# A change to a kernel

A Trainium2 kernel in raw Bass. Each change is traced through the code before it is run; then its result is given, and at the end why.

## The inputs

From the reference program:

~~~python
D_MODEL = 1024
BATCH = 1
SEQ = 256
DEPTH = 2
D_FF = 2816
CHUNK = 128
A_GROUPS = 8
A_GROUP_DIM = 128
A_WIDTH = A_GROUPS * A_GROUP_DIM
B_HEAD_DIM = 64
B_WIDTH = D_MODEL
B_HEADS = B_WIDTH // B_HEAD_DIM
DECAY_LORA = 64
AAA_LORA = 64
MV_LORA = 32
GATE_WIDTH = 2 * D_MODEL
SHIFT_WIDTH_FIRST = 3 * B_WIDTH + DECAY_LORA + AAA_LORA
SHIFT_WIDTH_REST = SHIFT_WIDTH_FIRST + MV_LORA
IN_WIDTH_FIRST = GATE_WIDTH + 2 * A_WIDTH + SHIFT_WIDTH_FIRST
IN_WIDTH_REST = GATE_WIDTH + 2 * A_WIDTH + SHIFT_WIDTH_REST
NORM_EPS = 1e-6
LN_EPS = 1e-5
GN_EPS = 64e-5
_first_inputs = first_inputs
_narrow_inputs = first_inputs
N_MIXERS = 2
HEAD_DIM = 64
FOX_HEADS = D_MODEL // HEAD_DIM
DIL_HEADS = D_MODEL // HEAD_DIM
DIL_CONFIGS = ((128, 1), (512, 4), (2048, 16))
N_DIL_GROUPS = len(DIL_CONFIGS)
ROPE_THETA = 500000.0
ROPE_DIM = HEAD_DIM // 4
Q_BLOCK = 128
EPS = 1e-6
MACARON_WEIGHT = 0.5
N_SUBLAYERS = 3
N_FOX_LAYERS = (DEPTH + 1) // 2
N_DIL_LAYERS = DEPTH // 2
def setup_inputs(seed=0):
    out = dict(first_inputs(seed))
    for name, value in second_inputs(seed + 1).items():
        if name != "x":
            out[name + "_2"] = value
    return out
def setup_inputs(seed=0):
    import zlib
    import numpy as np
    out = dict(_drawn_inputs(seed))
    spreads = {}
    factors = {'mod_b_2': 8.0,
     'norm_g_2': 8.0,
     'fox_b_f_2': 2.909,
     'fox_q_g_2': 8.0,
     'fox_k_g_2': 8.0,
     'dil_q_g_2': 8.0,
     'dil_k_g_2': 8.0}
    for name, (base, spread) in spreads.items():
        noise = np.random.default_rng([zlib.crc32(name.encode()), seed]).standard_normal(out[name].shape)
        drawn = base * np.exp(spread * noise) if base else spread * noise
        out[name] = __import__('jax').numpy.asarray(drawn.astype(out[name].dtype))
    for name, factor in factors.items():
        out[name] = (out[name] * factor).astype(out[name].dtype)
    return out
~~~

## The kernel

This version passes the check below. Parts that the changes do not touch are left out, as marked.

~~~python
import numpy as np
import concourse.bass as bass
from concourse import mybir
F32 = mybir.dt.float32
F32R = mybir.dt.float32r
I32 = mybir.dt.int32
I8 = mybir.dt.int8
ALU = mybir.AluOpType
ACT = mybir.ActivationFunctionType
AX = mybir.AxisListType
P = 128
T = 256
D = 1024
DT = D // P
FF = 2816
FT = FF // P
HEADS = 16
HD = 64
CH = 128
NCH = T // CH
TPU = 16
HALF = TPU // 2
DOWN_UNITS = FT * DT // TPU
FFN_UNITS = FT + DOWN_UNITS
NORM_EPS = 1e-6
LN_EPS = 1e-5
GN_EPS = 64e-5
# ... lines 28 to 34 stand in the diff
AHEAD = 3
# ... lines 36 to 38 left out
    for _name, _n in (("ffn1_norm", 8), ("mix_norm", 8), ("ffn2_norm", 8), ("ln_g", 8), ("ln_b", 8),
                      ("mu", 26), ("a0", 8), ("v0", 8), ("k_k", 8), ("k_a", 8), ("r_k", 8),
                      ("gn_g", 8), ("gn_b", 8)):
        COL[_name, _l] = _at
        _at += _n
for _name, _n in (("final_norm", 8), ("norm_g", 48), ("fox_g", 2), ("dil_g", 6), ("inv_freq", 1)):
    COL[_name] = _at
    _at += _n
# ... lines 47 to 72 stand in the diff
    ends = [(2 * FT * e - 1) // HALF + 1 if e else 0 for e in (d, d + 1)]
    return range(*ends)
class Plan:
# ... lines 76 to 78 left out
        self.emptied = {"act": 0, "dve": 0}
# ... lines 80 to 85 left out
    def use(self, key, engine, at_once=True):
        self.uses[key] = (len(self.order), engine)
        self.order.append(key)
        if at_once:
            self.fill(key)
            self.empty(key)
    def empty(self, key):
        engine = self.uses[key][1]
# ... lines 94 to 100 left out
    def load_units(self, count=1):
        for _ in range(count):
            n = sum(kind == "unit" for kind, _ in self.items)
            self.item_of["unit", n] = len(self.items)
            self.items.append(("unit", n))
    def load_mod(self):
        self.item_of["mod", self.mods] = len(self.items)
        self.items.append(("mod", self.mods))
        self.mods += 1
def make_plan():
    p = Plan()
    def ffn(i):
# ... lines 113 to 123 stand in the diff
        p.stream(("mix", l), 37)
# ... lines 125 to 144 left out
        for s in range(4):
            p.use(("bonus", l, s), "dve")
        for s in range(4):
# ... lines 148 to 156 stand in the diff
                p.use(("y", l, c), "act", at_once=False)
            if a == "y":
                p.fill(("y", l, c))
                p.empty(("y", l, c))
# ... lines 161 to 169 stand in the diff
            if b and i == GATE_STEPS[0]:
# ... lines 171 to 190 left out
    for l in range(2):
# ... lines 192 to 209 left out
        p.stream(("out", 2 + l), 4)
# ... lines 211 to 236 stand in the diff
def ffn_norm(i):
    return (0, 2, 3, 5, 7, 9, 10, 12)[i]
PLAN = make_plan()
def build_program(nc, src, out):
    sem = {}
    def signal(name):
        sem[name] = nc.alloc_semaphore(name)
        return sem[name]
    at = [nc.sbuf_base + (-nc.sbuf_base) % 64]
    def place(name, shape, dt=F32, where=None):
        size = int(np.prod(shape[1:])) * (1 if dt == I8 else 4)
        size += -size % 32
        if where is None:
            where = at[0]
            at[0] += size
        return nc.alloc_sbuf_tensor_at(name, list(shape), dt, offset=where)
# ... lines 253 to 255 left out
    h = place("h_split", [P, 2, DT, T], F32R)
    pieces_at = at[0]
# ... lines 258 to 264 stand in the diff
    gain2 = place("modulated_gain", [P, 6, DT])
    gate2 = place("residual_gate", [P, 6, DT])
# ... lines 267 to 271 left out
    def over(name, shape, kb, dt=F32):
        return place(name, shape, dt, where=arena + int(kb * KB))
# ... lines 274 to 277 left out
    k_ = over("k", [P, DT, T], 8)
    v_ = over("v", [P, DT, T], 16)
    decay = over("decay", [P, NCH, D], 24)
    a_ = over("a", [P, DT, T], 32)
    kk = over("kk", [P, DT, T], 40)
    va = over("va", [P, DT, T], 48)
    u_ = over("u", [P, DT, T], 56)
    bonus = v_first
# ... lines 286 to 294 left out
    pair = over("pair", [P, 2, 2, T], 64)
# ... lines 296 to 311 stand in the diff
    yb_hi = over("yb_hi", [P, DT, T], 8, F32R)
# ... lines 313 to 319 stand in the diff
# ... lines 320 to 338 left out
    sv = nc.alloc_psum_tensor("solve_banks", [P, 5, 512], F32)
    def c_(name):
        a, n = CONST[name]
        return const[:, a:a + n]
    ident, mean_w, head_w, tri, mask = (c_(n) for n in ("ident", "mean", "head", "tri", "mask"))
    def col(name, i=0, l=None):
# ... lines 345 to 351 stand in the diff
# ... lines 352 to 356 left out
    lin_filled = signal("lin_filled")
    emptied = {"act": signal("emptied_by_act"), "dve": signal("emptied_by_dve")}
# ... lines 359 to 372 left out
    mod_summed = signal("mod_summed")
# ... lines 374 to 386 left out
    scaled = signal("scaled")
# ... lines 388 to 399 stand in the diff
# ... lines 400 to 493 left out
    def wait_filled(eng, key):
        eng.wait_ge(lin_filled, PLAN.filled[key])
        return lin[:, PLAN.uses[key][0] % 3, :]
    def wait_emptied(eng, key):
        _, engine, count = PLAN.uses[key]
        eng.wait_ge(emptied[engine], count)
# ... lines 500 to 512 left out
        l, sub = divmod(n - 7, 3)
# ... lines 514 to 524 left out
    with nc.Block() as block:
        @block.sync
        def _(sp):
# ... lines 528 to 577 left out
# ... lines 578 to 589 stand in the diff
            next_half = [0]
            def link(ins):
                steps[0] += 1
                ins.then_inc(act_step, 1)
                act.wait_ge(act_step, steps[0])
# ... lines 595 to 605 left out
            def square(key, in_):
# ... lines 607 to 611 left out
            def root(out_, in_):
# ... lines 613 to 640 left out
            def ffn(i):
                base = FFN_AT[i]
                norm(ffn_norm(i))
                for j in range(FT):
                    keep_ahead(base + 2 * j + 1)
                    bank = wait_filled(act, ("gu", i, j))
                    n = FT * i + j
                    if n >= 3:
                        wait_emptied(act, gu_key(n - 3))
                    nc.scalar.activation(silu[:, n % 3, :], bank[:, 0:T], ACT.Silu).then_inc(silu_ready, 1)
                    if j:
                        hidden_high(i, j - 1)
                hidden_high(i, FT - 1)
                for d in range(4):
                    halves = down_halves(d)
                    keep_ahead(base + 2 * FT + halves[1])
                    early_square(("down", i), d)
                    keep_ahead(base + 2 * FT + halves[-1])
# ... lines 659 to 773 left out
            def group_norm(stage, l, s):
                w = slice(2 * s, 2 * s + 2)
                if stage == "square":
                    wait_emptied(act, ("gmean", l, s))
                    nc.scalar.activation(k_[:, w, :], r_[:, w, :], ACT.Square).then_inc(group_squared, 1)
                elif stage == "root":
                    root(k_[:, w, :], k_[:, w, :])
                elif stage == "high":
                    act.wait_ge(yb_temp, 4 * l + s + 1)
                    nc.scalar.activation(yb_hi[:, w, :], r_[:, w, :], ACT.Copy).then_inc(yb_hi_ready, 1)
# ... lines 784 to 790 stand in the diff
                    if q:
                        act.wait_ge(scaled, q)
                    nc.scalar.activation(e_pos[:], cum, ACT.Exp)
                    nc.scalar.activation(e_neg[:], cum, ACT.Exp, scale=-1.0).then_inc(emptied["act"], 1)
                elif stage == "score0":
# ... lines 796 to 807 stand in the diff
            def attention(l):
# ... lines 809 to 816 left out
                half = base
# ... lines 818 to 890 left out
        def _(dve):
# ... lines 892 to 894 left out
            def link(ins):
                steps[0] += 1
                ins.then_inc(dve_step, 1)
                dve.wait_ge(dve_step, steps[0])
# ... lines 899 to 948 left out
            def mod_dot(m, t):
                item = PLAN.item_of["mod", m]
                n = 2 * m + t
                if t == 0:
                    dve.wait_ge(raw_loaded[item % RAW_SLOTS], 16 * (item // RAW_SLOTS + 1))
                w = raw[:, item % RAW_SLOTS, t * D:(t + 1) * D]
                V.tensor_tensor_reduce(out=w, in0=w, in1=c_rows[:], scale=1.0, scalar=mod[:, n:n + 1], op0=ALU.mult,
                                       op1=ALU.add, accum_out=mod[:, n:n + 1]).then_inc(mod_summed, 1)
# ... lines 957 to 961 left out
            def ffn(i):
                base = FFN_AT[i]
                norm(ffn_norm(i))
                for j in range(FT):
                    keep_ahead(base + 2 * j + 1)
                    n = FT * i + j
                    bank = wait_filled(dve, ("gu", i, j))
                    dve.wait_ge(silu_ready, n + 1)
                    if n >= 3:
# ... lines 971 to 977 stand in the diff
                        hidden_rest(i, j - 1)
                hidden_rest(i, FT - 1)
# ... lines 980 to 986 stand in the diff
                bank = pairs(wait_filled(dve, key))
                if factor is not None:
                    V.scalar_tensor_tensor(x[:, c:c + 2, :], bank, factor, x[:, c:c + 2, :], ALU.mult, ALU.add)\
                        .then_inc(emptied["dve"], 1)
                else:
                    V.scalar_tensor_tensor(x[:, c, :], bank[:, 0, :], gate2[:, which, c:c + 1], x[:, c, :],
                                           ALU.mult, ALU.add)
                    V.scalar_tensor_tensor(x[:, c + 1, :], bank[:, 1, :], gate2[:, which, c + 1:c + 2],
                                           x[:, c + 1, :], ALU.mult, ALU.add).then_inc(emptied["dve"], 1)
            def rwkv(l):
# ... lines 997 to 1066 left out
                for s in range(4):
                    roots[0] += 1
# ... lines 1069 to 1075 stand in the diff
                    bs = bs_b[:, 2 * s * CH:(2 * s + 2) * CH].rearrange("p (g t) -> p g t", g=2)
                    bank4 = bank.rearrange("p (g j t) -> p g j t", g=2, j=NCH)
# ... lines 1078 to 1080 left out
                    ins.then_inc(emptied["dve"], 1)
# ... lines 1082 to 1087 left out
                for s in range(4):
                    n = 4 * l + s
                    if s >= 2:
                        wait_filled(dve, ("bonus", l, s - 2))
                    for c in (2 * s, 2 * s + 1):
                        ins = V.scalar_tensor_tensor(pair[:, s % 2, c % 2, :], r_[:, c, :], col("r_k", c, l),
                                                     k_[:, c, :], ALU.mult, ALU.mult)
                    ins.then_inc(rk_ready, 1)
# ... lines 1096 to 1104 stand in the diff
                gates = base + 2 * 21
                solve("cum", l, 0)
                for c, i, a, b in SOLVE:
                    if a:
                        solve(a, l, c)
                    if b:
                        solve(b, l, c + 1)
# ... lines 1112 to 1120 stand in the diff
                        solve("cum", l, c + 2)
# ... lines 1122 to 1197 left out
            def bonus_of(l, s):
                bank = wait_filled(dve, ("bonus", l, s))
                w = slice(2 * s, 2 * s + 2)
                V.tensor_tensor(bonus[:, w, :], pairs(bank), v_[:, w, :], ALU.mult).then_inc(emptied["dve"], 1)
# ... lines 1202 to 1208 stand in the diff
                    if c >= 2:
# ... lines 1210 to 1256 stand in the diff
                        w = slice(64 * hh, 64 * hh + 64)
                        ins = V.tensor_scalar(s0[w, w], b4[w, 2 * P + 64 * hh:2 * P + 64 * hh + 64],
                                              state_scale[w, b:b + 1], None, ALU.mult)
                    ins.then_inc(rec_dve, 1)
                elif stage == "rhs1":
                    dve.wait_ge(rec_pe, 5 * q + 4)
# ... lines 1263 to 1269 stand in the diff
                norm(8 + 3 * l)
# ... lines 1271 to 1288 left out
                half = base
# ... lines 1290 to 1349 left out
                for hd in range(HEADS):
                    dve.wait_ge(probs_ready, HEADS * l + hd + 1)
                    lg = logits[hd % 2]
                    st = stat[:, hd % 2, :]
# ... lines 1354 to 1366 left out
            dve.wait_ge(consts_loaded, 64)
            dve.wait_ge(c_ready, 1)
            for l in range(2):
# ... lines 1370 to 1390 stand in the diff
            def bank_for(key):
                n = PLAN.uses[key][0]
                if n >= 3:
                    wait_emptied(pe, PLAN.order[n - 3])
                return lin[:, n % 3, :]
# ... lines 1396 to 1596 left out
                    two_tiles(proj + 8 + 2 * s, ("pb", l, s), (YB, YB))
# ... lines 1598 to 1613 left out
            def group_norm(stage, l, s):
                w = slice(2 * s, 2 * s + 2)
                if stage == "mean":
                    bank = bank_for(("gmean", l, s))
                    wait_emptied(pe, ("y", l, 2 * s + 1))
                    M(bank, head_w, r_[:, w, :], start=True, stop=True).then_inc(lin_filled, 1)
                elif stage == "var":
                    bank = bank_for(("gvar", l, s))
                    pe.wait_ge(group_squared, 4 * l + s + 1)
                    M(bank, head_w, k_[:, w, :], start=True, stop=True).then_inc(lin_filled, 1)
            def solve(stage, l, c):
                q, b = DT * l + c, c % 2
# ... lines 1626 to 1632 stand in the diff
                    for j in range(NCH):
                        ins = M(bank[:, j * (CH + 1):(j + 1) * (CH + 1)], decay[:, j, c * P:(c + 1) * P], tri,
# ... lines 1635 to 1703 stand in the diff
                        M(b4[:, 3 * P + 64 * hh:3 * P + 64 * hh + 64], akt(2 * hh + 1), v_tok(1, hh),
                          start=(hh == 0), stop=False, skip_group_check=True)
                    M(b4[:, 3 * P:4 * P], ar[:, b, 1, 0:CH], s0[:], start=False, stop=True, skip_group_check=True)\
                        .then_inc(rec_pe, 1)
# ... lines 1708 to 1714 stand in the diff
                    y = lin[:, PLAN.uses["y", l, c][0] % 3, :]
                    M(y[:, CH:2 * CH], s0[:], ar[:, b, 1, CH:2 * CH], start=True, stop=False, skip_group_check=True)
                    pe.wait_ge(rec_dve, 5 * q + 5)
                    for hh in range(2):
# ... lines 1719 to 1725 stand in the diff
# ... lines 1726 to 1728 left out
                half = base
                def finish_qk(g, c):
# ... lines 1731 to 1733 left out
                    M(bank, head_w, pieces[:, p % 2, :, :], start=True, stop=True).then_inc(lin_filled, 1)
# ... lines 1735 to 1825 left out
def constants():
    i = np.arange(P)
    const = np.zeros((P, NCONST), np.float32)
    def put(name, value):
        a, n = CONST[name]
        const[:, a:a + n] = value
    put("ident", np.eye(P))
    put("mean", 1.0 / D)
    put("head", i[:, None] // HD == i[None, :] // HD)
# ... lines 1835 to 1851 stand in the diff
# ... lines 1852 to 1884 left out
    def ffn(gate, up, w_down):
        stream.extend(units(zip(tiles(gate), tiles(up))))
        stream.extend(down(w_down))
# ... lines 1888 to 1892 left out
        pa, pb = tiles(a["w_proj_a"][l]), tiles(a["w_proj_b"][l])
# ... lines 1894 to 1919 left out
    def put(key, v):
        n = v.shape[-1] // P
        cols[:, COL[key]:COL[key] + n] = column(v)
# ... lines 1923 to 1963 left out
~~~

## The check

Each version is built for the chip and then run in the instruction-level simulator with its race detector on. The run must end, and the outputs must be finite and agree with the reference within bounds. A version can fail by a data race, a semaphore race, a deadlock, NaN or inf, wrong values, a read of memory that it has not written, or a refusal by the build. The simulator fills memory that was never written with NaN and refuses most reads of bytes that still belong to an earlier tile.

## Change 1, to the kernel above

~~~diff
--- before.py
+++ after.py
@@ -28,7 +28,8 @@
 DECAY_SCALE = float(np.exp(-0.5))
 NEG = -1e30
 GROUPS = 3
-LEVELS = (2, 4, 8, 16, 32, 64)
+SUB = CH // 2
+LEVELS = (1, 2, 4, 8, 16, 32)
 MOD_UNITS = 72
 RAW_SLOTS = 3
 SPLIT_SLOTS = 4
@@ -47,26 +48,27 @@
 NCOLS = _at
 CONST = {}
 _at = 0
-for _name, _n in (("ident", P), ("mean", P), ("head", P), ("tri", 129), ("mask", 2 * P), ("neg2", P), ("neg2t", P), ("one", 1), ("norm_eps", 1), ("ln_eps", 1)):
+for _name, _n in (("ident", P), ("mean", P), ("head", P), ("tri", 129), ("mask", 2 * P), ("ident_sub", SUB), ("norm_eps", 1), ("ln_eps", 1)):
     CONST[_name] = (_at, _n)
     _at += _n
 NCONST = _at
-FIRST_HALF = ("score0", "score1", "score2", "score3", "low", "z0", "p0", "t0", "z1", "p1", "t1", "z2", "p2", "t2")
-SECOND_HALF = ("z3", "p3", "t3", "z4", "p4", "t4", "z5", "p5", "rhs0", "u0", "st", "rhs1", "u1", "y")
-CUM_STEP = 11
+FIRST_HALF = ("score0", "score1", "seed", "z0", "p0", "z1", "p1", "z2", "p2", "z3", "p3")
+SECOND_HALF = ("z4", "p4", "zlast", "plast", "rhs0", "u0", "st", "rhs1", "u1", "y", None)
+CUM_STEP = 9
 MOD_FFN = 6
+MOD_NETWORKS = 7
 MOD_SPREAD = ((0,), (1,), ())
-MOD_DOTS = {2: (0, 0), 5: (0, 1), 9: (1, 0), 11: (1, 1)}
+MOD_DOTS = {2: 0, 5: 1}
 MOD_AT = {}
-GATE_STEPS = range(5, 10)
-GATE_TAKEN = 10
-SPLIT_STEPS = (6, 7)
-GROUP_STEPS = {0: "mean", 1: "square", 3: "var", 5: "invert0", 6: "invert1", 7: "root", 8: "scale", 9: "affine",
-               10: "bonus", 11: "high", 12: "rest"}
+GATE_STEPS = range(3, 9)
+GATE_TAKEN = 9
+SPLIT_STEPS = (4, 7)
+GROUP_STEPS = ({2: "mean", 4: "square", 6: "var", 8: "invert0", 10: "invert1"},
+               {0: "root", 2: "scale", 4: "affine", 6: "bonus", 8: "high", 10: "rest"})
 SOLVE = [(c, i, SECOND_HALF[i] if c >= 0 else None, FIRST_HALF[i] if c < DT - 1 else None)
          for c in range(-1, DT) for i in range(len(FIRST_HALF))]
 def group_norm_at(c, i):
-    return (GROUP_STEPS[i], c // 2 - 1) if c >= 2 and c % 2 == 0 and i in GROUP_STEPS else (None, None)
+    return (GROUP_STEPS[c % 2][i], c // 2 - 1) if c >= 2 and i in GROUP_STEPS[c % 2] else (None, None)
 def mod_done(j):
     return (j - 4) // 3 if j >= 4 and (j - 4) % 3 == 0 and (j - 4) // 3 < MOD_FFN else None
 def down_halves(d):
@@ -113,11 +115,11 @@
         p.stream(("ffn", i), FFN_UNITS)
         for j in range(FT):
             p.use(("gu", i, j), "dve")
-            if i < 4 and mod_done(j) is not None:
+            if i < MOD_NETWORKS and mod_done(j) is not None:
                 MOD_AT["ffn", i, mod_done(j)] = len(MOD_AT)
         for d in range(DT // 2):
             p.use(("down", i, d), "dve")
-            if i < 4:
+            if i < MOD_NETWORKS:
                 MOD_AT["ffn", i, MOD_FFN + d] = len(MOD_AT)
     for l in range(2):
         ffn(2 * l)
@@ -148,9 +150,8 @@
             p.use(("vt", l, s), "act")
         p.use(("cum", l, 0), "act")
         for c, i, a, b in SOLVE:
-            if i == 0 and c >= 0:
-                for n in range(2):
-                    MOD_AT["solve", l, c, n] = len(MOD_AT)
+            if i == 0 and c == DT - 1:
+                MOD_AT["solve", l] = len(MOD_AT)
             if b and i == GATE_TAKEN:
                 p.empty(("gate", l, c + 1))
             if a == "st":
@@ -161,9 +162,8 @@
             if b == "score0":
                 p.use(("kbt", l, c + 1), "act")
             if b and b[:5] == "score":
-                p.use(("score", l, c + 1, int(b[5])), "dve")
-            elif b == "low":
-                p.use(("low", l, c + 1), "dve")
+                for hh in range(2):
+                    p.use(("score", l, c + 1, 2 * int(b[5]) + hh), "dve")
             stage, s = group_norm_at(c, i)
             if stage in ("mean", "var"):
                 p.use(("g" + stage, l, s), "dve")
@@ -211,26 +211,21 @@
         for d in range(4):
             p.use(("out", 2 + l, d), "dve")
         ffn(5 + 2 * l)
-    for l in range(2):
-        for i in (2 * l, 2 * l + 1):
-            done = 0
-            at = [3 * m + 4 for m in range(MOD_FFN)]
-            at += [FT + (down_halves(d)[0] + AHEAD) // 2 + 1 for d in range(DT // 2)]
-            for n in at:
-                p.load_units(n - done)
-                done = n
-                p.load_mod()
-            p.load_units(FFN_UNITS - done)
-            if i == 2 * l:
-                p.load_units(22)
-                for c in range(-1, DT):
-                    if c >= 0:
-                        p.load_mod()
-                    if c < DT - 1:
-                        p.load_units()
-                    if c >= 0:
-                        p.load_mod()
-                p.load_units(37 - 30 + 4)
+    for i in range(MOD_NETWORKS):
+        done = 0
+        at = [3 * m + 4 for m in range(MOD_FFN)]
+        at += [FT + (down_halves(d)[0] + AHEAD) // 2 + 1 for d in range(DT // 2)]
+        for n in at:
+            p.load_units(n - done)
+            done = n
+            p.load_mod()
+        p.load_units(FFN_UNITS - done)
+        if i in (0, 2):
+            p.load_units(21 + DT + 1)
+            p.load_mod()
+            p.load_units(37 - 21 - DT - 1 + 4)
+        elif i in (4, 6):
+            p.load_units((13, 36)[(i - 4) // 2] + 4)
     p.load_units(p.units - sum(kind == "unit" for kind, _ in p.items))
     assert p.mods == MOD_UNITS == len(MOD_AT)
     return p
@@ -258,7 +253,7 @@
     pieces = place("squares", [P, 2, 2, T])
     v_first = place("v_first", [P, DT, T])
     const = place("constants", [P, NCONST])
-    level_masks = place("level_masks", [P, 2, len(LEVELS), P], I8)
+    level_masks = place("level_masks", [P, len(LEVELS), 2, SUB], I8)
     cols = place("columns", [P, NCOLS])
     mod = place("modulation", [P, 144])
     c_rows = place("condition_rows", [P, D])
@@ -296,16 +291,15 @@
     e_pos = nc.alloc_sbuf_tensor_at("exp_pos", [P, NCH, CH + 1], F32, offset=pieces_at)
     e_neg = nc.alloc_sbuf_tensor_at("exp_neg", [P, NCH, CH + 1], F32, offset=pieces_at + 1056)
     gbk = (over("scores_0", [P, 4, 4 * CH], 64), over("scores_1", [P, 4, 4 * CH], 72))
-    t_inv = over("inverse", [P, 2, 4, CH], 80)
-    q_inv = over("inverse_t", [P, 2, 4, CH], 84)
-    z_neg = over("z_neg", [P, 2, 4, CH], 88)
+    tq = over("inverse_blocks", [P, 2, 2, 4, SUB], 80)
+    q_full = over("inverse_t", [P, 2, 4, CH], 84)
+    z_ = over("z", [P, 2, 4, SUB], 88)
     ar = over("alpha_rho", [P, 2, NCH, 2 * CH], 92)
-    beta = over("beta", [P, 2, NCH, CH], 96)
-    kappa = over("kappa", [P, 2, NCH, CH], 98)
-    kbt = over("kappa_beta_tok", [P, 2, 2, P], 100)
-    kb0 = over("kappa_beta_0", [P, 2, CH], 102)
+    beta = over("beta", [P, NCH, CH], 96)
+    kappa = over("kappa", [P, NCH, CH], 97)
+    kbt = over("kappa_beta_tok", [P, 2, 2, P], 98)
     rh = nc.alloc_sbuf_tensor_at("rhs", [P, P], F32, offset=pieces_at + 2144)
-    nu = nc.alloc_sbuf_tensor_at("neg_u", [P, P], F32, offset=pieces_at + 2656)
+    ut = nc.alloc_sbuf_tensor_at("u_tokens", [P, P], F32, offset=pieces_at + 2656)
     s0 = nc.alloc_sbuf_tensor_at("state", [P, P], F32, offset=pieces_at + 3168)
     ya_hi = over("ya_hi", [P, DT, T], 48, F32R)
     ya_lo = over("ya_lo", [P, DT, T], 56, F32R)
@@ -313,7 +307,7 @@
     yb_lo = over("yb_lo", [P, DT, T], 0, F32R)
     gate_sig = over("gate_sigmoids", [P, 2, DT, T], 32)
     merged = over("merged", [P, DT, T], 32)
-    level_floats = over("level_floats", [P, 2, len(LEVELS), P], 90)
+    level_floats = over("level_floats", [P, len(LEVELS), 2, SUB], 90)
     qk = over("qk", [P, GROUPS, 2 * DT, T], 0)
     vtok = over("v_tokens", [P, GROUPS, NCH, D], 48)
     amask = over("attention_mask", [P, GROUPS, 3 * P], 72)
@@ -345,7 +339,8 @@
         a = COL[name if l is None else (name, l)] + i
         return cols[:, a:a + 1]
     def wide(ap, n, dim=1):
-        return ap.unsqueeze(dim).to_broadcast([P, n, ap.shape[-1]])
+        shape = list(ap.shape)
+        return ap.unsqueeze(dim).to_broadcast(shape[:dim] + [n] + shape[dim:])
     consts_loaded = signal("consts_loaded")
     x_loaded = [signal(f"x_loaded_{i}") for i in range(4)]
     masks_loaded = signal("masks_loaded")
@@ -388,12 +383,11 @@
     group_squared = signal("group_squared")
     t_ready = [signal(f"t_ready_{b}") for b in range(2)]
     q_copied = [signal(f"q_copied_{b}") for b in range(2)]
-    q_started = [signal(f"q_started_{b}") for b in range(2)]
+    cleared = [signal(f"cleared_{b}") for b in range(2)]
     q_final = [signal(f"q_final_{b}") for b in range(2)]
     z_done = [signal(f"z_done_{b}") for b in range(2)]
     z_ready = [signal(f"z_ready_{b}") for b in range(2)]
     p_done = [signal(f"p_done_{b}") for b in range(2)]
-    turned = [signal(f"turned_{b}") for b in range(2)]
     rec_pe = signal("recurrence_products")
     rec_dve = signal("recurrence_kept")
     yb_temp = signal("yb_temp")
@@ -578,12 +572,22 @@
             sp.wait_ge(stored, 4 * 16)
         @block.gpsimd
         def _(pool):
+            pool.wait_ge(consts_loaded, 64)
             pool.wait_ge(masks_loaded, 16)
             nc.gpsimd.tensor_copy(level_masks[:], level_floats[:]).then_inc(masks_ready, 1)
             for l in range(2):
                 pool.wait_ge(small_loaded, 80 * (l + 1))
                 nc.gpsimd.affine_select(out=ws_t[:], in_=ws_t[:], compare_op=ALU.is_ge, fill=0.0, base=0,
                                         pattern=[[0, DT], [1, CH]], channel_multiplier=-1).then_inc(zeroed, 1)
+                for c in range(DT):
+                    b, n = c % 2, (DT * l + c) // 2
+                    if c < 2:
+                        pool.wait_ge(scaled, DT * l + 1)
+                    if n:
+                        pool.wait_ge(q_copied[b], n)
+                        pool.wait_ge(q_final[b], n)
+                    nc.gpsimd.tensor_copy(tq[:, b, :, :, :].rearrange("p h a t -> p (h a) t"),
+                                          wide(c_("ident_sub"), 8)).then_inc(cleared[b], 1)
         @block.scalar
         def _(act):
             steps = [0]
@@ -784,7 +788,8 @@
             def solve(stage, l, c):
                 q, b = DT * l + c, c % 2
                 n = q // 2
-                four = lambda i: sv[:, 2 * b + i, :].rearrange("p (a t) -> p a t", a=4)
+                z_bank, zlast_bank = (bank.rearrange("p (a t) -> p a t", a=4) for bank in
+                                      (sv[:, 2 * b, 4 * SUB:8 * SUB], sv[:, 2 * b + 1, 0:4 * SUB]))
                 if stage == "cum":
                     bank = wait_filled(act, ("cum", l, c))
                     cum = bank[:, 0:NCH * (CH + 1)].rearrange("p (j t) -> p j t", j=NCH)
@@ -796,12 +801,18 @@
                     bank = wait_filled(act, ("kbt", l, c))
                     nc.scalar.activation(kbt[:, b, :, :], bank[:, 0:2 * P].rearrange("p (a t) -> p a t", a=2),
                                          ACT.Copy).then_inc(emptied["act"], 1)
+                elif stage == "zlast":
+                    act.wait_ge(z_done[b], 6 * n + 6)
+                    nc.scalar.activation(z_[0:SUB, b, :, :], zlast_bank[0:SUB], ACT.Copy).then_inc(z_ready[b], 1)
+                    act.wait_ge(t_ready[b], 6 * n + 6)
+                    nc.scalar.activation(q_full[SUB:CH, b, :, 0:SUB], tq[SUB:CH, b, 1, :, :], ACT.Copy)
+                    for hh in range(2):
+                        ins = nc.scalar.activation(q_full[0:SUB, b, 2 * hh:2 * hh + 2, SUB:CH],
+                                                   tq[0:SUB, b, 1, 2 * (1 - hh):2 * (2 - hh), :], ACT.Copy)
+                    ins.then_inc(q_copied[b], 1)
                 elif stage[0] == "z":
                     act.wait_ge(z_done[b], 6 * n + int(stage[1]) + 1)
-                    nc.scalar.activation(z_neg[:, b, :, :], four(0), ACT.Copy, scale=-1.0).then_inc(z_ready[b], 1)
-                elif stage[0] == "t":
-                    act.wait_ge(turned[b], 5 * n + int(stage[1]) + 1)
-                    nc.scalar.activation(q_inv[:, b, :, :], four(0), ACT.Copy).then_inc(q_copied[b], 1)
+                    nc.scalar.activation(z_[:, b, :, :], z_bank, ACT.Copy).then_inc(z_ready[b], 1)
                 elif stage == "y":
                     bank = wait_filled(act, ("y", l, c))
                     nc.scalar.activation(r_[:, c, :], bank[:, 0:T], ACT.Copy).then_inc(emptied["act"], 1)
@@ -971,7 +982,7 @@
                         dve.wait_ge(hidden_ready, n - 2)
                     V.tensor_tensor(product[:, n % 3, :], silu[:, n % 3, :], bank[:, T:2 * T], ALU.mult)\
                         .then_inc(emptied["dve"], 1)
-                    if i < 4 and 0 < j <= 3 * MOD_FFN:
+                    if i < MOD_NETWORKS and 0 < j <= 3 * MOD_FFN:
                         for t in MOD_SPREAD[(j - 1) % 3]:
                             mod_dot(MOD_AT["ffn", i, (j - 1) // 3], t)
                     if j:
@@ -980,7 +991,7 @@
                 for d in range(4):
                     for n, w in enumerate(down_halves(d)):
                         keep_ahead(base + 2 * FT + w)
-                        if i < 4 and n < 2:
+                        if i < MOD_NETWORKS and n < 2:
                             mod_dot(MOD_AT["ffn", i, MOD_FFN + d], n)
                     residual(("down", i, d), 2 * d, 0.5 if i < 4 else None, (i - 4) // 2 * 3 + (i - 4) % 2 * 2)
             def residual(key, c, factor, which):
@@ -1069,7 +1080,7 @@
                     root_wait()
                     w = slice(2 * s, 2 * s + 2)
                     link(V.tensor_tensor(kk[:, w, :], kk[:, w, :], bonus[:, w, :], ALU.mult))
-                    link(V.tensor_tensor(a_[:, w, :], kk[:, w, :], a_[:, w, :], ALU.mult))
+                    link(V.scalar_tensor_tensor(a_[:, w, :], kk[:, w, :], -1.0, a_[:, w, :], ALU.mult, ALU.mult))
                 for s in range(4):
                     bank = wait_filled(dve, ("sgu", l, s))
                     w = slice(2 * s, 2 * s + 2)
@@ -1096,9 +1107,7 @@
                     if s:
                         bonus_of(l, s - 1)
                 bonus_of(l, 3)
-                for b in (beta, kappa):
-                    V.memset(b[0:64, 1, :, :], 0.0)
-                    V.memset(b[64:128, 0, :, :], 0.0)
+                V.memset(q_full[0:SUB, :, :, 0:SUB], 0.0)
                 link(V.memset(s0[:], 0.0))
                 if l == 0:
                     dve.wait_ge(masks_ready, 1)
@@ -1112,9 +1121,8 @@
                     stage, s = group_norm_at(c, i)
                     if stage:
                         group_norm(stage, l, s)
-                    if a and i in MOD_DOTS:
-                        which, t = MOD_DOTS[i]
-                        mod_dot(MOD_AT["solve", l, c, which], t)
+                    if c == DT - 1 and i in MOD_DOTS:
+                        mod_dot(MOD_AT["solve", l], MOD_DOTS[i])
                     if b and i in SPLIT_STEPS:
                         keep_ahead(gates + 2 * (c + 1) + 1, 1 + SPLIT_STEPS.index(i))
                     if i == len(SECOND_HALF) - 1 and c + 2 < DT:
@@ -1202,7 +1210,7 @@
             def solve(stage, l, c):
                 q, b = DT * l + c, c % 2
                 n = q // 2
-                four = lambda i: sv[:, 2 * b + i, :].rearrange("p (a t) -> p a t", a=4)
+                p_banks = sv[:, 2 * b:2 * b + 2, 0:4 * SUB].rearrange("p h (a t) -> p h a t", a=4)
                 b4 = sv[:, 4, :]
                 if stage == "cum":
                     wait_emptied(dve, ("cum", l, c))
@@ -1210,47 +1218,45 @@
                         wait_filled(dve, ("y", l, c - 2))
                     in_chunks = lambda t: t[:, c, :].rearrange("p (j t) -> p j t", j=NCH)
                     neg_incl = e_neg[:, :, 1:CH + 1]
-                    V.tensor_tensor(ar[:, b, :, 0:CH], in_chunks(kk), e_pos[:, :, 0:CH], ALU.mult)
+                    for sub in range(2):
+                        t = slice(SUB * sub, SUB * (sub + 1))
+                        V.tensor_tensor(ar[:, b, :, SUB * (1 - sub):SUB * (2 - sub)], in_chunks(kk)[:, :, t],
+                                        e_pos[:, :, t], ALU.mult)
                     V.tensor_tensor(ar[:, b, :, CH:2 * CH], in_chunks(r_), e_pos[:, :, 1:CH + 1], ALU.mult)
                     for o, t in ((kappa, k_), (beta, a_)):
-                        for hh in range(2):
-                            w = slice(64 * hh, 64 * hh + 64)
-                            V.tensor_tensor(o[w, hh, :, :], in_chunks(t)[w], neg_incl[w], ALU.mult)
-                    for i, t in enumerate((k_, a_)):
-                        V.tensor_tensor(kb0[:, i, :], t[:, c, 0:CH], e_neg[:, 0, 1:CH + 1], ALU.mult)
+                        V.tensor_tensor(o[:], in_chunks(t), neg_incl, ALU.mult)
                     V.tensor_tensor(state_scale[:, b:b + 1], e_pos[:, 0, CH:CH + 1], e_neg[:, 1, 0:1], ALU.mult)\
                         .then_inc(scaled, 1)
                 elif stage[:5] == "score":
-                    i = int(stage[5])
-                    bank = wait_filled(dve, ("score", l, c, i))
-                    V.tensor_tensor(gbk[b][:, i, :].rearrange("p (a t) -> p a t", a=2),
-                                    bank.rearrange("p (a t) -> p a t", a=2), wide(mask, 2), ALU.mult)\
-                        .then_inc(emptied["dve"], 1)
-                elif stage == "low":
-                    bank = wait_filled(dve, ("low", l, c))
-                    V.tensor_tensor(t_inv[:, b, :, :], bank.rearrange("p (a t) -> p a t", a=4),
-                                    wide(c_("neg2"), 4), ALU.mult).then_inc(emptied["dve"], 1)
-                    wait_emptied(dve, ("low", l, c))
-                    V.tensor_tensor(t_inv[:, b, :, :], t_inv[:, b, :, :], wide(ident, 4), ALU.add)\
-                        .then_inc(t_ready[b], 1)
-                    link(V.tensor_tensor(q_inv[:, b, :, :], gbk[b][:, :, 0:CH], wide(c_("neg2t"), 4), ALU.mult))
-                    V.tensor_tensor(q_inv[:, b, :, :], q_inv[:, b, :, :], wide(ident, 4), ALU.add)\
-                        .then_inc(q_started[b], 1)
+                    j = int(stage[5])
+                    for hh in range(2):
+                        bank = wait_filled(dve, ("score", l, c, 2 * j + hh))
+                        V.tensor_tensor(gbk[b][:, 2 * hh + j, :].rearrange("p (a t) -> p a t", a=2),
+                                        bank.rearrange("p (a t) -> p a t", a=2), wide(mask, 2), ALU.mult)\
+                            .then_inc(emptied["dve"], 1)
+                elif stage == "plast":
+                    dve.wait_ge(p_done[b], 7 * n + 7)
+                    V.tensor_copy(q_full[SUB:CH, b, :, SUB:CH], p_banks[SUB:CH, 0, :, :]).then_inc(q_final[b], 1)
+                elif stage == "seed":
+                    dve.wait_ge(cleared[b], n + 1)
+                    dve.wait_ge(p_done[b], 7 * n + 1)
+                    for straight in range(2):
+                        for h_ in range(2):
+                            a = slice(2 * (h_ ^ 1 ^ straight), 2 * (h_ ^ 1 ^ straight) + 2)
+                            bank = sv[:, 2 * b + straight, 4 * SUB * h_:4 * SUB * (h_ + 1)]
+                            ins = V.copy_predicated(tq[:, b, h_, a, :], wide(level_masks[:, 0, h_, :], 2),
+                                                    bank.rearrange("p (a t) -> p a t", a=4)[:, a, :])
+                    ins.then_inc(t_ready[b], 1)
                 elif stage[0] == "p":
-                    s = int(stage[1])
-                    dve.wait_ge(p_done[b], 6 * n + s + 1)
-                    if s < 5:
-                        V.copy_predicated(t_inv[:, b, :, :], wide(level_masks[:, 0, s, :], 4), four(1))\
-                            .then_inc(t_ready[b], 1)
-                    else:
-                        V.copy_predicated(q_inv[:, b, :, :], wide(level_masks[:, 1, s, :], 4), four(1))\
-                            .then_inc(q_final[b], 1)
+                    s = int(stage[1]) + 1
+                    dve.wait_ge(p_done[b], 7 * n + s + 1)
+                    V.copy_predicated(tq[:, b, :, :, :], wide(level_masks[:, s, :, :], 4, 2), p_banks)                        .then_inc(t_ready[b], 1)
                 elif stage == "rhs0":
                     dve.wait_ge(rec_pe, 5 * q + 1)
                     V.tensor_copy(rh[:], b4[:, 0:P]).then_inc(rec_dve, 1)
                 elif stage == "u0":
                     dve.wait_ge(rec_pe, 5 * q + 2)
-                    V.tensor_scalar(nu[:], b4[:, P:2 * P], -1.0, None, ALU.mult).then_inc(rec_dve, 1)
+                    V.tensor_copy(ut[:], b4[:, P:2 * P]).then_inc(rec_dve, 1)
                 elif stage == "st":
                     dve.wait_ge(rec_pe, 5 * q + 3)
                     for hh in range(2):
@@ -1263,7 +1269,7 @@
                     V.tensor_copy(rh[:], b4[:, 3 * P:4 * P]).then_inc(rec_dve, 1)
                 elif stage == "u1":
                     dve.wait_ge(rec_pe, 5 * q + 5)
-                    V.tensor_scalar(nu[:], b4[:, 0:P], -1.0, None, ALU.mult).then_inc(rec_dve, 1)
+                    V.tensor_copy(ut[:], b4[:, 0:P]).then_inc(rec_dve, 1)
             def attention(l):
                 base = MIX_AT[2 + l]
                 ng = (1, 3)[l]
@@ -1370,21 +1376,26 @@
                 ffn(2 * l)
                 rwkv(l)
                 ffn(2 * l + 1)
-            dve.wait_ge(mod_summed, 2 * MOD_UNITS)
-            for l in range(2):
-                for sub in range(3):
-                    w = 3 * l + sub
-                    a = 72 * l + 24 * sub
+            def modulate(*subs):
+                for w in subs:
+                    a = 24 * w
                     g = COL["norm_g"] + 8 * w
+                    dve.wait_ge(mod_summed, a + 24)
                     link(V.tensor_scalar(gain2[:, w, :], mod[:, a + 8:a + 16], 1.0, None, ALU.add))
                     link(V.tensor_tensor(gain2[:, w, :], gain2[:, w, :], cols[:, g:g + 8], ALU.mult))
-                    link(V.tensor_scalar(gate2[:, w, :], mod[:, a + 16:a + 24], 1.0 if sub == 1 else 0.5, None,
+                    link(V.tensor_scalar(gate2[:, w, :], mod[:, a + 16:a + 24], 1.0 if w % 3 == 1 else 0.5, None,
                                          ALU.mult))
+            modulate(0, 1, 2)
             norm(6)
-            for l in range(2):
-                ffn(4 + 2 * l)
-                attention(l)
-                ffn(5 + 2 * l)
+            ffn(4)
+            attention(0)
+            modulate(3)
+            ffn(5)
+            modulate(4)
+            ffn(6)
+            modulate(5)
+            attention(1)
+            ffn(7)
         @block.tensor
         def _(pe):
             M = nc.tensor.matmul
@@ -1626,7 +1637,10 @@
                 n = q // 2
                 zb, pb, b4 = sv[:, 2 * b, :], sv[:, 2 * b + 1, :], sv[:, 4, :]
                 part = lambda i: slice(i * CH, (i + 1) * CH)
-                lt, rbt, akt, rkt = (lambda i, a=a: gbk[b][:, i, part(a)] for a in range(4))
+                rbt, akt, rkt = (lambda i, a=a: gbk[b][:, i, part(a)] for a in (1, 2, 3))
+                half = lambda i: slice(SUB * i, SUB * (i + 1))
+                slot = lambda i, sub: 2 * (i // 2 ^ sub) + i % 2
+                blocks = [(i, sub) for i in range(4) for sub in range(2)]
                 v_tok = lambda j, hh: v_[:, c, j * CH + 64 * hh:j * CH + 64 * hh + 64]
                 if stage == "cum":
                     bank = bank_for(("cum", l, c))
@@ -1635,69 +1649,82 @@
                                 start=True, stop=True)
                     ins.then_inc(lin_filled, 1)
                 elif stage[:5] == "score":
-                    i = int(stage[5])
-                    hh, j = i // 2, i % 2
-                    if i == 0:
+                    j = int(stage[5])
+                    if j == 0:
                         pe.wait_ge(scaled, q + 1)
                         bank = bank_for(("kbt", l, c))
-                        for a in range(2):
-                            ins = nc.tensor.transpose(bank[:, part(a)], kb0[:, a, :], ident)
+                        for a, t in enumerate((kappa, beta)):
+                            ins = nc.tensor.transpose(bank[:, part(a)], t[:, 0, :], ident)
                         ins.then_inc(lin_filled, 1)
-                    bank = bank_for(("score", l, c, i))
-                    M(bank[:, 0:2 * CH], beta[:, hh, j, :], ar[:, b, j, :], start=True, stop=True)
-                    M(bank[:, 2 * CH:4 * CH], kappa[:, hh, j, :], ar[:, b, j, :], start=True, stop=True)\
-                        .then_inc(lin_filled, 1)
-                elif stage == "low":
-                    bank = bank_for(("low", l, c))
+                    banks = [bank_for(("score", l, c, 2 * j + hh)) for hh in range(2)]
+                    for a, t in enumerate((beta, kappa)):
+                        for hh in range(2):
+                            w = half(hh)
+                            ins = M(banks[hh][:, 2 * a * CH:2 * (a + 1) * CH], t[w, j, :], ar[w, b, j, :],
+                                    start=True, stop=True)
+                            if a:
+                                ins.then_inc(lin_filled, 1)
+                elif stage == "seed":
+                    if n:
+                        pe.wait_ge(q_final[b], n)
+                    for j in range(NCH):
+                        for sub in range(2):
+                            for hh in range(2):
+                                w, i = half(hh), 2 * hh + j
+                                al, be = ar[w, b, j, half(1 - sub)], beta[w, j, half(sub)]
+                                a = slot(i, sub)
+                                M(sv[half(sub), 2 * b + (hh == sub), half(a)], al, be, start=True, stop=True)
+                                ins = M(sv[half(1 - sub), 2 * b + (hh != sub), half(4 + a)], be, al,
+                                        start=True, stop=True)
+                    ins.then_inc(p_done[b], 1)
+                elif stage == "zlast":
+                    pe.wait_ge(t_ready[b], 6 * n + 6)
+                    w = half(0)
                     for i in range(4):
-                        ins = M(bank[:, part(i)], ar[:, b, i % 2, 0:CH], beta[:, i // 2, i % 2, :],
+                        ins = M(pb[w, half(i)], gbk[b][w, i, half(0)], tq[w, b, 0, i, :], start=True, stop=True)
+                    ins.then_inc(z_done[b], 1)
+                elif stage == "plast":
+                    pe.wait_ge(z_ready[b], 6 * n + 6)
+                    w = half(0)
+                    for i in range(4):
+                        ins = M(zb[half(1), half(i)], z_[w, b, i, :], tq[w, b, 1, slot(i, 1), :], start=True, stop=True)
+                    ins.then_inc(p_done[b], 1)
+                elif stage[0] == "z":
+                    pe.wait_ge(t_ready[b], 6 * n + int(stage[1]) + 1)
+                    for i, sub in blocks:
+                        w, a = half(sub), slot(i, sub)
+                        ins = M(zb[half(1 - sub), half(4 + a)], gbk[b][w, i, half(1 - sub)], tq[w, b, 0, a, :],
                                 start=True, stop=True)
-                    ins.then_inc(lin_filled, 1)
-                elif stage[0] == "z":
-                    s = int(stage[1])
-                    pe.wait_ge(t_ready[b], 6 * n + s + 1)
-                    if s:
-                        pe.wait_ge(q_copied[b], 5 * n + s)
-                    for i in range(4):
-                        ins = M(zb[:, part(i)], lt(i), t_inv[:, b, i, :], start=True, stop=True)
                     ins.then_inc(z_done[b], 1)
                 elif stage[0] == "p":
-                    s = int(stage[1])
-                    if s == 0:
-                        pe.wait_ge(q_started[b], n + 1)
-                    pe.wait_ge(z_ready[b], 6 * n + s + 1)
-                    for i in range(4):
-                        if s < 5:
-                            ins = M(pb[:, part(i)], q_inv[:, b, i, :], z_neg[:, b, i, :], start=True, stop=True)
-                        else:
-                            ins = M(pb[:, part(i)], z_neg[:, b, i, :], q_inv[:, b, i, :], start=True, stop=True)
+                    pe.wait_ge(z_ready[b], 6 * n + int(stage[1]) + 1)
+                    for i, sub in blocks:
+                        w, a = half(1 - sub), slot(i, sub)
+                        z, qt = z_[w, b, a, :], tq[w, b, 1, a, :]
+                        M(zb[half(sub), half(a)], qt, z, start=True, stop=True)
+                        ins = M(pb[w, half(a)], z, qt, start=True, stop=True)
                     ins.then_inc(p_done[b], 1)
-                elif stage[0] == "t":
-                    s = int(stage[1])
-                    pe.wait_ge(t_ready[b], 6 * n + s + 2)
-                    for i in range(4):
-                        ins = nc.tensor.transpose(zb[:, part(i)], t_inv[:, b, i, :], ident)
-                    ins.then_inc(turned[b], 1)
                 elif stage == "rhs0":
-                    pe.wait_ge(q_final[b], n + 1)
                     for hh in range(2):
                         ins = M(b4[:, 64 * hh:64 * hh + 64], akt(2 * hh), v_tok(0, hh), start=True, stop=True)
                     ins.then_inc(rec_pe, 1)
                 elif stage == "u0":
                     pe.wait_ge(rec_dve, 5 * q + 1)
+                    pe.wait_ge(q_copied[b], n + 1)
+                    pe.wait_ge(q_final[b], n + 1)
                     for hh in range(2):
-                        ins = M(b4[:, P + 64 * hh:P + 64 * hh + 64], q_inv[:, b, 2 * hh, :],
+                        ins = M(b4[:, P + 64 * hh:P + 64 * hh + 64], q_full[:, b, 2 * hh, :],
                                 rh[:, 64 * hh:64 * hh + 64], start=True, stop=True)
                     ins.then_inc(rec_pe, 1)
                 elif stage == "st":
                     pe.wait_ge(rec_dve, 5 * q + 2)
                     M(b4[:, 2 * P:3 * P], kbt[:, b, 0, :], v_[:, c, 0:P], start=True, stop=False)
-                    M(b4[:, 2 * P:3 * P], kbt[:, b, 1, :], nu[:], start=False, stop=True).then_inc(rec_pe, 1)
+                    M(b4[:, 2 * P:3 * P], kbt[:, b, 1, :], ut[:], start=False, stop=True).then_inc(rec_pe, 1)
                     y = bank_for(("y", l, c))
                     for hh in range(2):
                         w = slice(64 * hh, 64 * hh + 64)
                         M(y[w, 0:CH], v_tok(0, hh), rkt(2 * hh), start=True, stop=False)
-                        M(y[w, 0:CH], nu[:, w], rbt(2 * hh), start=False, stop=True)
+                        M(y[w, 0:CH], ut[:, w], rbt(2 * hh), start=False, stop=True)
                 elif stage == "rhs1":
                     pe.wait_ge(rec_dve, 5 * q + 3)
                     for hh in range(2):
@@ -1708,7 +1735,7 @@
                 elif stage == "u1":
                     pe.wait_ge(rec_dve, 5 * q + 4)
                     for hh in range(2):
-                        ins = M(b4[:, 64 * hh:64 * hh + 64], q_inv[:, b, 2 * hh + 1, :], rh[:, 64 * hh:64 * hh + 64],
+                        ins = M(b4[:, 64 * hh:64 * hh + 64], q_full[:, b, 2 * hh + 1, :], rh[:, 64 * hh:64 * hh + 64],
                                 start=True, stop=True)
                     ins.then_inc(rec_pe, 1)
                 elif stage == "y":
@@ -1719,7 +1746,7 @@
                         w = slice(64 * hh, 64 * hh + 64)
                         M(y[w, CH:2 * CH], v_tok(1, hh), rkt(2 * hh + 1), start=False, stop=False,
                           skip_group_check=True)
-                        ins = M(y[w, CH:2 * CH], nu[:, w], rbt(2 * hh + 1), start=False, stop=(hh == 1),
+                        ins = M(y[w, CH:2 * CH], ut[:, w], rbt(2 * hh + 1), start=False, stop=(hh == 1),
                                 skip_group_check=True)
                     ins.then_inc(lin_filled, 1)
             def attention(l):
@@ -1835,17 +1862,17 @@
     mid = CH // 2 - 1
     put("tri", -DECAY_SCALE * ((i[:, None] <= np.arange(CH + 1)[None, :] - 1).astype(np.float64)
                                - (i[:, None] <= mid)))
-    put("mask", np.concatenate([i[:, None] < i[None, :], i[:, None] <= i[None, :]], 1))
-    below = (i[:, None] % 2 == 1) & (i[None, :] == i[:, None] - 1)
-    put("neg2", -1.0 * below)
-    put("neg2t", -1.0 * below.T)
-    put("one", 1.0)
+    swapped = (i + SUB) % CH
+    put("mask", np.concatenate([i[:, None] < swapped[None, :], i[:, None] <= i[None, :]], 1))
+    put("ident_sub", i[:, None] % SUB == i[None, :SUB])
     put("norm_eps", NORM_EPS)
     put("ln_eps", LN_EPS)
-    levels = np.zeros((P, 2, len(LEVELS), P), np.float32)
+    levels = np.zeros((2, SUB, len(LEVELS), 2, SUB), np.float32)
+    e = np.arange(SUB)
     for s, m in enumerate(LEVELS):
-        b = (i[:, None] // m % 2 == 1) & (i[None, :] // m == i[:, None] // m - 1)
-        levels[:, 0, s], levels[:, 1, s] = b, b.T
+        b = (e[:, None] // m % 2 == 1) & (e[None, :] // m == e[:, None] // m - 1)
+        levels[:, :, s, 0], levels[:, :, s, 1] = b, b.T
+    levels = levels.reshape(P, len(LEVELS), 2, SUB)
     rope = np.zeros((P, P), np.float32)
     for base in (0, HD):
         for f in range(8):
~~~

### Trace

1. Hunks in order.
   - Constants: `SUB`=64, `LEVELS` from 1 to 32, `ident_sub` for `neg2`/`neg2t`/`one`. New stage lists of 11 steps, `CUM_STEP`=9, gate steps 3 to 8, `GROUP_STEPS` split by parity of `c`.
   - Plan: mods over 7 networks plus one per solve. Four "score" uses in two stages; "low" gone. Load order rewritten.
   - Buffers: `tq`, `q_full`, `z_`, single `beta`/`kappa`, `kbt` moved, `ut` for `nu`, smaller masks. `wide` generalised.
   - Semaphores: `q_started`, `turned` removed; `cleared` added.
   - GpSimd: clears `tq` per chunk. ScalarE: z, zlast. VectorE: mods, negated `a_`, `q_full` memset, solve, `modulate`. TensorE: seed, z, p, zlast, plast. Host constants.

2. Space at arena offsets: `tq` is 2·2·4·64·4 = 4096 bytes (80 to 84), `q_full` 4096 (84 to 88), `z_` 2048 (88 to 90), `ar` 4096 (92 to 96), `beta` 1024 (96), `kappa` 1024 (97), `kbt` 2048 (98 to 100). No overlap among these. `level_floats` is 3072 bytes (90 to 93) and meets `ar`; the first `ar` write follows `dve.wait_ge(masks_ready, 1)`, after GpSimd's copy. Constants and masks shrink.

3. Mod counts: 7·10 + 2 = 72 = `MOD_UNITS`. Use order is ffn0, solve0, ffn1, ffn2, solve1, ffn3 to ffn6, the load order too. `modulate(0,1,2)` needs 72 sums and 42 mods (84 sums) precede it. `modulate(3)` needs 96 after ffn4's 104; (4) needs 120 of 124; (5) needs 144 of 144. All are met by earlier VectorE work.
   Could the solve's mod block the raw ring of 3? It follows 30 mix units. The last `keep_ahead` before it, at c=6, asks half 42+14+1=57, plus 2 = 59, so unit 29, the item just ahead of the mod. That fits 3 slots.

4. Seed layout. `slot` = 2·(hh^sub)+j. The first product writes partitions half(sub), bank 2b+(hh==sub), columns half(a), so straight=1 holds a in 0..1 and straight=0 a in 2..3. VectorE reads with h_=0, a from 2·(1^straight): the same. The second writes half(1-sub), bank 2b+(hh != sub), columns half(4+a); straight=1 holds a in 2..3, and h_=1 gives 2·straight. Every byte read is written, in both partition halves.

5. Do two row tiles meet in one bank and quadrant? The Trainium skill's PSUM page says different row tiles of one tiling mode writing one bank × quadrant collide, and that different quadrants of a bank run clean for pairs of engines. In seed, bank 2b half s comes only from rows hh != s, bank 2b+1 half s only from hh == s. z and p write `zb[half(s)]` from rows 1-s and `pb[half(s)]` from rows s. zlast writes pb half 0 from rows 0, plast zb half 1 from rows 0. No meeting in a quadrant. In scores each row half has its own bank. The same page also quotes a bank-wide vendor rule for row tiles, which leaves a small doubt.

6. Algebra. `ar` holds alpha with time halves swapped, and the mask uses `swapped`. z: lhsT `gbk[w, i, half(1-sub)]` is L^T of block sub, giving L·T on partitions half(1-sub). Q of block sub lies there too, so `M(zb.., qt, z)` is T·L·T and `M(pb.., z, qt)` its transpose. Slots match `p_banks` h=0 (zb) and h=1 (pb). p0 uses level 1 (m=2), p4 level 5 (m=32), seed level 0 (m=1).
   The final block: zlast gives L21·T11 on partitions 0..63; plast gives its transpose product with Q22 (slot(i,1), partitions 0..63) on half 1. `q_full` rows are swapped time, as `rh` is from swapped `akt` and `ar`: upper right from `tq[0:SUB]` with slots 2(1-hh)+j, lower left from slot i, upper left zero. Columns are natural, so `ut` is natural. The sign moved into `a_`, which beta and its transpose carry; u turns positive. Consistent.

7. Counts per n: t_ready seed+p0..p4 = 6; z0 waits 6n+1, z4 6n+5, zlast 6n+6. p_done = 1+5+1 = 7; p0 waits 7n+2, plast 7n+7. z_done and z_ready = 6. For q=0, 8 and 15 (n=0, 4, 7) producers match waits. "zlast"/"plast" are tested before the first-letter branches; `if a:` skips None.

8. Clears: b=0, c=0, l=0 waits scaled 1. c=2 waits `q_copied[0]`≥1 and `q_final[0]`≥1. q_final follows p_done 7, so TensorE's last `tq` read is over; q_copied follows ScalarE's read. For l=1, c=0, n=4 with scaled 9. VectorE's seed waits `cleared` n+1. Source `ident_sub` is behind `consts_loaded`; shape [P,8,64] both sides.

9. Single `beta`/`kappa`: "cum" c+2 is written at step 10 of iteration c. The last readers are score and seed of c+1, steps 0 to 2; VectorE's seed wait on p_done covers them, the transposes included, as the skill says matmuls complete in program order. `e_pos` is guarded by scaled.

10. Removed waits. rhs0 lost q_final; u0 now has both q_copied and q_final. rhs0 reads `gbk`, covered by t_ready of seed, after the score writes on VectorE. b4[0:P] was last read by u1 of q-1, covered by 5q in y. `q_full` overwrites: ScalarE passed y of c-2 before zlast, VectorE passed rec_pe; u1's reads are over. zb/pb: seed waits q_final≥n; zlast's ScalarE read is covered by z_ready in plast. `z_` rewrites follow the next z_done, behind p.

11. Linear banks: c=2 and c=4 open gate (step 3), y and var (step 6), then cum at step 9, which is fourth and needs the gate emptied at step 9. The gate fills by step 8, so an order exists. ScalarE's own order at step 9 (gate, y, cum) stands in lines left out. Score takes two banks at once after kbt; three slots hold these.

12. Operands: mask, `tq` and PSUM data have three free dims; only one input is in PSUM, and one VectorE read spans two banks, which the skill allows. ScalarE and VectorE partition ranges agree, 64 to 64. The memset of `q_full` at 84 to 88 precedes the solve; earlier tenants of those bytes are in lines left out.

13. Weighing: no printed line fails. The riskiest new access is the GpSimd rewrite of `tq`, closed by `pool.wait_ge(q_copied[b], n)` with `pool.wait_ge(q_final[b], n)`. Residual risk is the step 9 coincidence, the earlier tenants of 80 to 88, and the row-tile rule. The forecast is a pass.

Verdict before the run: it passes the check (chance of passing: 80 in 100).

### Result

The version passed the check. It also gave the right result on a Trainium2 chip.

## Why change 1 passed

A near version failed with a data race:

~~~text
PsumBankConflict: PSUM bank conflict (core 0): PE WRITE(solve_banks) and the earlier PE WRITE(solve_banks) both use PSUM bank 4, partitions 0-31, and nothing orders them: the earlier instruction is PE instruction #2705 and engine PE is only synchronized with PE instructions through #2699. PSUM collision: two Tensor Engine matmuls from different row tiles (stationary operands at SBUF partitions 0 and 64, tiling mode 64x64) write the same PSUM bank quadrant (partitions 0-63 and 0-63) without ordering. The PE array runs different row tiles of one tiling mode concurrently; on trn2 this is NRT error 1004 (PSUM_COLLISION) at 4 or more fp32 columns per matmul and silently wrong sums at 1-2 columns. [cut]
~~~

From that version to this one (the hunks that bear on the fault; 5 others are left out):

~~~diff
--- before.py
+++ after.py
@@ -1210,5 +1211,5 @@
                 q, b = DT * l + c, c % 2
                 n = q // 2
-                p_bank = sv[:, 2 * b + 1, :]
+                p_banks = sv[:, 2 * b:2 * b + 2, 0:4 * SUB].rearrange("p h (a t) -> p h a t", a=4)
                 b4 = sv[:, 4, :]
                 if stage == "cum":
@@ -1236,13 +1237,19 @@
                 elif stage == "plast":
                     dve.wait_ge(p_done[b], 7 * n + 7)
-                    V.tensor_copy(q_full[SUB:CH, b, :, SUB:CH],
-                                  p_bank[SUB:CH, 0:4 * SUB].rearrange("p (a t) -> p a t", a=4)).then_inc(q_final[b], 1)
-                elif stage == "seed" or stage[0] == "p":
-                    s = 0 if stage == "seed" else int(stage[1]) + 1
-                    if s == 0:
-                        dve.wait_ge(cleared[b], n + 1)
+                    V.tensor_copy(q_full[SUB:CH, b, :, SUB:CH], p_banks[SUB:CH, 0, :, :]).then_inc(q_final[b], 1)
+                elif stage == "seed":
+                    dve.wait_ge(cleared[b], n + 1)
+                    dve.wait_ge(p_done[b], 7 * n + 1)
+                    for straight in range(2):
+                        for h_ in range(2):
+                            a = slice(2 * (h_ ^ 1 ^ straight), 2 * (h_ ^ 1 ^ straight) + 2)
+                            bank = sv[:, 2 * b + straight, 4 * SUB * h_:4 * SUB * (h_ + 1)]
+                            ins = V.copy_predicated(tq[:, b, h_, a, :], wide(level_masks[:, 0, h_, :], 2),
+                                                    bank.rearrange("p (a t) -> p a t", a=4)[:, a, :])
+                    ins.then_inc(t_ready[b], 1)
+                elif stage[0] == "p":
+                    s = int(stage[1]) + 1
                     dve.wait_ge(p_done[b], 7 * n + s + 1)
-                    V.copy_predicated(tq[:, b, :, :, :], wide(level_masks[:, s, :, :], 4, 2),
-                                      p_bank.rearrange("p (h a t) -> p h a t", h=2, a=4)).then_inc(t_ready[b], 1)
+                    V.copy_predicated(tq[:, b, :, :, :], wide(level_masks[:, s, :, :], 4, 2), p_banks)                        .then_inc(t_ready[b], 1)
                 elif stage == "rhs0":
                     dve.wait_ge(rec_pe, 5 * q + 1)
@@ -1633,4 +1640,5 @@
                 rbt, akt, rkt = (lambda i, a=a: gbk[b][:, i, part(a)] for a in (1, 2, 3))
                 half = lambda i: slice(SUB * i, SUB * (i + 1))
+                slot = lambda i, sub: 2 * (i // 2 ^ sub) + i % 2
                 blocks = [(i, sub) for i in range(4) for sub in range(2)]
                 v_tok = lambda j, hh: v_[:, c, j * CH + 64 * hh:j * CH + 64 * hh + 64]
@@ -1665,6 +1673,8 @@
                                 w, i = half(hh), 2 * hh + j
                                 al, be = ar[w, b, j, half(1 - sub)], beta[w, j, half(sub)]
-                                M(pb[half(sub), half(i)], al, be, start=True, stop=True)
-                                ins = M(pb[half(1 - sub), half(4 + i)], be, al, start=True, stop=True)
+                                a = slot(i, sub)
+                                M(sv[half(sub), 2 * b + (hh == sub), half(a)], al, be, start=True, stop=True)
+                                ins = M(sv[half(1 - sub), 2 * b + (hh != sub), half(4 + a)], be, al,
+                                        start=True, stop=True)
                     ins.then_inc(p_done[b], 1)
                 elif stage == "zlast":
~~~

The easiest place to break is the 64-row matmuls that share the solve banks. The message and the Trainium skill's PSUM page give the rule: TensorE writes from different row tiles of one tiling mode must not meet unordered in one bank × quadrant.

The near version's seed sent every product to `pb`: `M(pb[half(sub), half(i)], al, be, ...)`, with operands at `w = half(hh)`. For sub=0, hh=0 reads rows from 0 and hh=1 rows from 64, both writing partitions 0-63 with no wait between. That matches the message's row tiles 0 and 64 and its output partitions. Seed is the likely pair, since the message prints no source line. The old p stage probably had the same fault: VectorE read both of its products from the one bank `p_bank = sv[:, 2 * b + 1, :]`, though its matmul lines are not printed. Disjoint columns did not help.

The new line picks the bank by row tile: `sv[half(sub), 2 * b + (hh == sub), half(a)]`, and `(hh != sub)` for the transposed product. Bank 2b, half s, then gets rows 1-s only; bank 2b+1, half s, gets rows s only. In p, `zb[half(sub), half(a)]` takes rows half(1-sub) and `pb[w, half(a)]` takes rows w, the same split. `slot` and the seed branch on VectorE read the blocks back from where they landed.

The trace in hindsight. Step 5 decided it: it recounted the row half behind each write in both solve banks and found none shared in a quadrant, which is exactly what the near version broke. Step 13 ranked the GpSimd rewrite of `tq` above it, but kept the row-tile rule as a residual risk. The bank-wide reading doubted in step 5 did not hurt this kernel: it passed the simulator and separately gave the right result on a chip. That step 3's "plus 2", the call's second argument, is added to the half asked rests on the unprinted body of `keep_ahead`. Step 11's order at step 9 and step 12's earlier tenants also rest on left-out lines; the result shows no failure from them.

To carry over. When a change splits full-height matmuls into 64-row tiles, list for each PSUM bank and partition half the operand rows that write it. Two row halves of one tiling mode that share a quadrant there, with no wait or explicit drain between, are a collision, even at disjoint columns.
